# A change to a kernel

A Trainium2 kernel in Tile. Each change is traced through the code before it is run; then its result is given, and at the end why.

## The inputs

From the reference program:

~~~python
D_MODEL = 1024
BATCH = 1
SEQ = 256
DEPTH = 2
N_MIXERS = 2
HEAD_DIM = 64
N_HEADS = D_MODEL // HEAD_DIM
ATTN_WIDTH = N_HEADS * HEAD_DIM
ROPE_THETA = 10000.0
NORM_EPS = 1e-6
NSA_KV_HEADS = 2
NSA_GROUP = N_HEADS // NSA_KV_HEADS
NSA_KV_WIDTH = NSA_KV_HEADS * HEAD_DIM
NSA_BRANCHES = 3
CMP_LEN = 32
CMP_STRIDE = 16
CMP_HIDDEN = 256
SLC_LEN = 64
SLC_TOP = 16
WIN_LEN = 512
NSA_IN = ATTN_WIDTH + 6 * NSA_KV_WIDTH + ATTN_WIDTH + NSA_BRANCHES * N_HEADS
SLC_Q_BLOCK = 32
WIN_Q_BLOCK = 128
DIL_PATTERNS = ((128, 1), (512, 4), (2048, 16))
DIL_GROUP_HEADS = (N_HEADS - 2 * (N_HEADS // 3), N_HEADS // 3, N_HEADS // 3)
DIL_IN = 4 * ATTN_WIDTH
DIL_Q_BLOCK = 32
CHUNK = 64
Q_BLOCK = 128
NEG_INF = -1e30
LN_EPS = 1e-5
RMS_EPS = 1e-6
MLA_HEADS = 8
MLA_Q_RANK = 384
MLA_KV_RANK = 256
MLA_NOPE = 64
MLA_ROPE = 32
MLA_V = 64
SWA_HEADS = 8
SWA_KV_HEADS = 2
SWA_WINDOW = 128
SWA_LEFT_CHUNKS = SWA_WINDOW // CHUNK
FOX_HEADS = 8
CK_HEADS = 8
CK_LEFT_CHUNKS = 8
def setup_inputs(seed=0):
    out = dict(first_inputs(seed))
    for name, value in second_inputs(seed + 1).items():
        if name != "x":
            out[name + "_2"] = value
    return out
def setup_inputs(seed=0):
    import zlib
    import numpy as np
    out = dict(_drawn_inputs(seed))
    spreads = {}
    factors = {'norm_g': 4.83,
     'ada_b': 4.11,
     'nsa_pe_k': 8.0,
     'nsa_pe_v': 8.0,
     'nsa_ck_w1': 3.87,
     'nsa_ck_w2': 3.81,
     'ab_q_norm_2': 8.0,
     'ab_kv_norm_2': 8.0,
     'ab_sinks_2': 8.0,
     'cd_rel_bias_2': 7.991}
    for name, (base, spread) in spreads.items():
        noise = np.random.default_rng([zlib.crc32(name.encode()), seed]).standard_normal(out[name].shape)
        drawn = base * np.exp(spread * noise) if base else spread * noise
        out[name] = jnp.asarray(drawn.astype(out[name].dtype))
    for name, factor in factors.items():
        out[name] = (out[name] * factor).astype(out[name].dtype)
    return out
~~~

## The kernel

This version passes the check below. Parts that the changes do not touch are left out, as marked.

~~~python
from contextlib import ExitStack, nullcontext
import numpy as np
import concourse.bass as bass
import concourse.tile as tile
from concourse import mybir
from concourse._compat import with_exitstack
F32 = mybir.dt.float32
F32R = mybir.dt.float32r
BF = mybir.dt.bfloat16
AF = mybir.ActivationFunctionType
ALU = mybir.AluOpType
AX = mybir.AxisListType
PSUM = bass.MemoryType.PSUM
D = 1024
DFF = 2816
NCMP = 15
ALPHA = float(4.0 ** 0.25)
MASKED = -1e30
SINK, HEAD, ATTN = 300, 60, 1200
UNIT, RAW, NB = 1024, 5, 8
LOWS = 1
ARAW = 3
GATE = 1
PH = (((0, 0), (1, 0), (0, 1), (1, 1)), ((0, 0), (0, 1), (1, 0), (1, 1)))
USEGATE = 1
# ... lines 26 to 31 stand in the diff
ONACT = ((1, 1),)
C_TRI, C_COSQ, C_SINQ, C_COSK, C_SINK = 0, 128, 256, 384, 512
C_MCOS, C_MSIN, C_CADD, C_C01, C_BLK = 640, 704, 768, 798, 828
C_SWQ = 836
C_N = 840
def host_consts():
    f = np.float32
    ident = np.eye(128, dtype=f)
    c = np.zeros((128, C_N), f)
    i = np.arange(128)
    c[:, C_TRI:C_TRI + 128] = (i[:, None] <= i[None, :])
    t = np.arange(256, dtype=f)
    def table(half, inv):
# ... lines 45 to 51 left out
    def put(o, a):
        n = a.shape[1]
        for b in range(2):
            c[:, o + b * n:o + (b + 1) * n] = a[b * 128:(b + 1) * 128]
    put(C_COSQ, cos * f(0.125))
    put(C_SINQ, sin * f(0.125))
# ... lines 58 to 61 left out
    end = 16 * np.arange(NCMP) + 31
    ok = end[None, :] <= np.arange(256)[:, None]
    put(C_CADD, np.where(ok, f(0), f(MASKED)).astype(f))
    put(C_C01, ok.astype(f))
    for h in range(8):
        c[h * NCMP:(h + 1) * NCMP, C_BLK + h] = 1
# ... lines 68 to 82 left out
    return ident, c, m
# ... lines 84 to 86 left out
def body(ctx: ExitStack, tc: tile.TileContext, A: dict, out: bass.AP, stop=None):
    nc = tc.nc
    pe, act, dve, pool = nc.tensor, nc.scalar, nc.vector, nc.gpsimd
    cp = ctx.enter_context(tc.tile_pool(name="cp", bufs=1))
    wp = ctx.enter_context(tc.tile_pool(name="wp", bufs=1))
    ap_ = ctx.enter_context(tc.tile_pool(name="act", bufs=1))
    pp = ctx.enter_context(tc.tile_pool(name="psum", bufs=1, space=PSUM))
    count = [0]
    def nm(s):
        count[0] += 1
        return f"{s}{count[0]}"
    def first(n):
        return tc.high_priority(offset=n)
    banks, turn = {}, {}
    def assign(**kinds):
        banks.clear()
        banks.update(kinds)
    def ps(kind):
        b = banks[kind]
        i = turn.get(kind, 0)
        turn[kind] = i + 1
        return pp.tile([128, 512], F32, tag=f"b{b[i % len(b)]}", name=nm("ps"))
    ident = cp.tile([128, 128], F32, name="ident")
    nc.sync.dma_start(ident, A["k_ident"])
    x = [ap_.tile([128, D], F32, name=f"x{b}") for b in range(2)]
    for b in range(2):
        nc.sync.dma_start(x[b], A["x"][0, b * 128:(b + 1) * 128, :])
    ccol = cp.tile([128, 8], F32, name="ccol")
    nc.sync.dma_start(ccol, A["c_col"])
    gcol = cp.tile([128, 8], F32, name="gcol")
    nc.sync.dma_start(gcol, A["g_col"])
    bcol = cp.tile([128, 16], F32, name="bcol")
    nc.sync.dma_start(bcol, A["b_col"])
# ... lines 120 to 124 left out
    cc = cp.tile([128, C_N], F32, name="cc")
    mask = cp.tile([128, 1536], BF, name="mask")
    identb = cp.tile([128, 128], BF, name="identb")
    dve.tensor_copy(identb, ident)
    def wide(name):
        return ap_.tile([128, D], F32, tag="bc", bufs=5, name=nm(name))
# ... lines 131 to 148 left out
    def opened(name):
        cm = tc.tile_pool(name=name, bufs=1)
        return cm, cm.__enter__()
    def closed(cm):
        cm.__exit__(None, None, None)
    specs, made = [], []
    state = {"next": 0, "live": 0, "gate": None, "hold": False}
# ... lines 156 to 159 left out
    def spec_cols(W, nk, groups):
        for cols in groups:
            step = UNIT // sum(b - a for a, b in cols)
            for k0 in range(0, nk, step):
                spec(W, k0, min(step, nk - k0), cols)
    def raw_tile():
        return wp.tile([128, UNIT], F32, tag="wraw", bufs=RAW, name=nm("wr"))
    def make():
        W, k0, nk, cols = specs[len(made)]
# ... lines 169 to 183 left out
    def get(n):
        state["live"] += n
        state["next"] += n
        pump()
        return made[state["next"] - n:state["next"]]
    def done(n):
        state["live"] -= n
        pump()
    def mm3(p, xt, k, w, kw, c, start, stop):
        products(p, [(xt, k, w, kw)], c, start, stop)
    def products(p, terms, c, start=True, stop=True, after=None):
        n = len(terms)
        for t0 in range(0, n, LOWS):
            group = range(t0, min(t0 + LOWS, n))
            for t in group:
                xt, k, w, kw = terms[t]
                pe.matmul(p, lhsT=xt[0][:, k, :], rhs=w[0][:, kw, c], start=start and t == 0, stop=False)
                pe.matmul(p, lhsT=xt[0][:, k, :], rhs=w[1][:, kw, c], start=False, stop=False)
            for t in group:
                xt, k, w, kw = terms[t]
                pe.matmul(p, lhsT=xt[1][:, k, :], rhs=w[0][:, kw, c], start=False, stop=stop and t == n - 1)
                if after is not None:
                    after(t)
    def dense_cols(xts, nk, n, sink, kind="mm"):
        step = UNIT // n
        units = -(-nk // step)
        ws = get(units)
        for tok in range(2):
            p = ps(kind)[:, :n]
            products(p, [(xts[tok], k, ws[k // step], k % step) for k in range(nk)], slice(0, n),
                     after=lambda k: tok and (k % step == step - 1 or k == nk - 1) and done(1))
            with first(SINK):
                sink(tok, p)
    xh = ap_.tile([128, 8, 256], F32R, name="xh")
    xl = ap_.tile([128, 8, 256], F32R, name="xl")
    def xt_tiles(tok):
        return tuple(t[:, :, tok * 128:(tok + 1) * 128] for t in (xh, xl))
    def dense_T(n, sink, kind="mm"):
        ws = get(4)
        for pair in range(n // 256):
            p = ps(kind)
            for c in range(2):
                cols = slice(pair * 256 + c * 128, pair * 256 + c * 128 + 128)
                o = p[:, c * 256:(c + 1) * 256]
                for k in range(8):
# ... lines 229 to 232 left out
                    if pair == n // 256 - 1 and c and k % 2:
                        done(1)
            with first(SINK):
                sink(pair, p)
    def to_T(src, n, xt, k0):
        p = ps("pt")
        for i in range(n):
            pe.transpose(p[:, i * 128:(i + 1) * 128], src[:, i * 128:(i + 1) * 128], ident)
        v = p[:, :n * 128].rearrange("p (k t) -> p k t", k=n)
        hi, lo = (t[:, k0:k0 + n, :] for t in xt)
        end = act.activation(hi, v, AF.Copy)
        dve.tensor_sub(lo, v, hi.bitcast(F32))
        return end
    def transposes(dst, srcs, eng, width=128):
        p = ps("pt")
        for i, s in enumerate(srcs):
            pe.transpose(p[:width, i * 128:(i + 1) * 128], s, ident)
        v = p[:width, :len(srcs) * 128].rearrange("p (k t) -> p k t", k=len(srcs))
        if eng is act:
            act.activation(dst, v, AF.Copy)
        else:
            dve.tensor_copy(dst, v)
    def blocks(t, n=4):
        return [t[:, i * 128:(i + 1) * 128] for i in range(n)]
    def rstd_of(var, scale, eps):
        v = small(2)
        dve.tensor_scalar(v[:, 0:1], var, scale, eps, op0=ALU.mult, op1=ALU.add)
# ... lines 260 to 265 left out
    def half(h):
        return slice(h * 512, (h + 1) * 512)
    def deepnorm(layer, which, last=False):
        g = row("lg", A[f"ln{which}_g_2"][layer], D)
        b = row("lb", A[f"ln{which}_b_2"][layer], D)
        nxt, stats = [None, None], {}
        def sink(tok, h, p):
            xx = x[tok]
            if h == 0:
                stats[tok] = small(12)
            dve.scalar_tensor_tensor(xx[:, half(h)], xx[:, half(h)], ALPHA, p, op0=ALU.mult, op1=ALU.add)
            dve.bn_stats(stats[tok][:, h * 6:h * 6 + 6], xx[:, half(h)])
            if h == 0:
                return
            mv = small(3)
            dve.bn_aggr(mv[:, 0:2], stats[tok].rearrange("p (c s) -> p c s", c=2))
            r = rstd_of(mv[:, 1:2], 1.0, 1e-5)
            if not last:
                nxt[tok] = xt_tiles(tok)
            for i in range(2):
                c = half(i)
                dve.scalar_tensor_tensor(xx[:, c], xx[:, c], mv[:, 0:1], g[:, c], op0=ALU.subtract, op1=ALU.mult)
                dve.scalar_tensor_tensor(xx[:, c], xx[:, c], r, b[:, c], op0=ALU.mult, op1=ALU.add)
                if last:
                    nc.sync.dma_start(out[0, tok * 128:(tok + 1) * 128, c], xx[:, c])
                else:
                    end = to_T(xx[:, c], 4, nxt[tok], i * 4)
                    if i == GATE:
                        gate = end
            return None if last else gate
        return sink, nxt
    def gated(tok, h, p, g, tp):
        t = tp.tile([128, 512], F32, tag="qq", bufs=2, name=nm("yt"))
        dve.tensor_mul(t, p, g[:, half(h)])
        dve.tensor_add(x[tok][:, half(h)], x[tok][:, half(h)], t)
    def halves_sumsq(tok, h, s):
        act.activation(junk[:, half(h)], x[tok][:, half(h)], AF.Square, accum_out=s[:, h:h + 1])
# ... lines 303 to 305 left out
    def release():
        state["hold"] = False
        if not HOLD:
            state["gate"] = None
        pump()
        state["gate"] = None
    def project_out(xts, sink):
        ws = []
        for tok, h in ((0, 0), (1, 0), (0, 1), (1, 1)):
            if tok == 0:
                ws += get(4)
            p = ps("y")
            state["hold"] = tok + h == 2
            products(p, [(xts[tok], k, ws[h * 4 + k // 2], k % 2) for k in range(8)], slice(0, 512),
                     after=lambda k: tok and k % 2 and done(1))
            with first(SINK):
                end = sink(tok, h, p)
# ... lines 323 to 351 stand in the diff
        if len(dst.shape) == 4:
            c = dst.shape[2]
            t1 = t1[:, :, None, :].to_broadcast([128, H, c, 2 * hd])
            t2 = t2[:, :, None, :].to_broadcast([128, H, c, 2 * hd])
        (pool if n == 512 else dve).tensor_add(dst, t1, t2)
    BLOCKS = ((0, 128), (128, 384))
    def scores(qT, kT, masks=None):
        p = ps("s")
        for tok, (c0, c1) in enumerate(BLOCKS):
            pe.matmul(p[:, c0:c1], lhsT=qT(tok), rhs=kT[:, :c1 - c0], start=True, stop=masks is None)
            if masks is not None:
                l, r, a, b = masks(tok)
                pe.matmul(p[:, c0 + a:c0 + b], lhsT=l, rhs=r, start=False, stop=True)
        return p
    def shifted(s, added, n2, tp, scale=1.0):
        e = tp.tile([128, 384], F32, tag="e", bufs=4, name=nm("e"))
        for i, (c0, c1) in enumerate(BLOCKS):
            state["dve"] = dve.tensor_tensor_reduce(out=e[:, c0:c1], in0=s[:, c0:c1], in1=added[:, 256 - (c1 - c0):], scale=-scale,
                                     scalar=3e38, op0=ALU.add, op1=ALU.min, accum_out=n2[:, i:i + 1])
        return e
    def exps(e, n2, den):
        for i, (c0, c1) in enumerate(BLOCKS):
            act.activation(e[:, c0:c1], e[:, c0:c1], AF.Exp, bias=n2[:, i:i + 1], scale=-1.0, accum_out=den[:, i:i + 1])
        return e
    def av(e, v, o, c0, start, eng, tp, stop=True):
        p = ps("pt")
        for i in range(3):
            pe.transpose(p[:, i * 128:(i + 1) * 128], e[:, i * 128:(i + 1) * 128], ident)
        t = tp.tile([128, 384], F32, tag="eT", bufs=3, name=nm("eT"))
        if eng is act:
            act.activation(t, p[:, :384], AF.Copy)
        else:
            dve.tensor_copy(t, p[:, :384])
        pe.matmul(o[0][:, c0:c0 + 64], lhsT=t[:, 0:128], rhs=v(0), start=start, stop=stop)
        pe.matmul(o[1][:, c0:c0 + 64], lhsT=t[:, 128:256], rhs=v(0), start=start, stop=False)
        pe.matmul(o[1][:, c0:c0 + 64], lhsT=t[:, 256:384], rhs=v(1), start=False, stop=stop)
    windows = [mask[:, i * 256:(i + 1) * 256] for i in range(3)]
    alibi, causal, chunks = (mask[:, a:a + 256] for a in (768, 1024, 1280))
    def chunk_masks(tok):
        return identb, mask[:, 1472:1536], tok * 128 + 64, tok * 128 + 128
    def by_head(t):
        return t.rearrange("p (h d) -> p h d", h=8)
    def close_heads(o, den, oxt, k0, tp):
        rd = tp.tile([128, 8, 2], F32, tag="rd", bufs=2, name=nm("rd"))
        dve.reciprocal(rd, den)
        for tok in range(2):
            t = tp.tile([128, 512], F32, tag="mix", bufs=2, name=nm("mix"))
# ... lines 399 to 405 stand in the diff
        for k0 in order:
            for cols in out_groups:
                for k in range(2):
                    spec(W, k0 + 2 * k, 2, cols[0:1])
    w_nsa, w_dil = A["nsa_w_in"][0], A["dil_w_in"][0]
    w_ab, w_cd = A["ab_w_in_2"][0], A["cd_w_in_2"][0]
    out_groups = [[(0, 512)], [(512, 1024)]]
# ... lines 413 to 423 stand in the diff
    spec_cols(A["ab_w_uq_2"][0], 3, [[(0, 384)], [(384, 768)]])
    spec_cols(A["ab_w_ukv_2"][0], 2, [[(0, 512)], [(512, 1024)]])
    spec_halves(A["ab_w_out_2"][0], (4, 0))
    ffn_groups = [(0, 256)] + [(a, a + 512) for a in range(256, DFF, 512)]
    def spec_ffn(layer):
        wg, wu, wd = A["ffn_w_gate_2"][layer], A["ffn_w_up_2"][layer], A["ffn_w_down_2"][layer]
        def down(g):
            for k in range(ffn_groups[g][0] // 128, ffn_groups[g][1] // 128):
                spec(wd, k, 1, [(0, D)])
        for g, cols in enumerate(ffn_groups):
            spec_cols(wg, 8, [[cols]])
            spec_cols(wu, 8, [[cols]])
# ... lines 436 to 439 left out
    spec_cols(w_cd, 8, [[(0, 512)], [(512, 1024)], [(1024, 1280)], [(1280, 1544)],
                        [(1544, 2056)], [(2056, 2568)], [(2568, 3080)]])
    spec_halves(A["cd_w_out_2"][0], (0, 4))
    spec_ffn(1)
    hc = cp.tile([128, 8], F32, name="hc")
    cs = cp.tile([128, 8], F32, name="cs")
    act.activation(hc, ccol, AF.Tanh, scale=0.5)
    dve.scalar_tensor_tensor(hc, hc, 1.0, ccol, op0=ALU.add, op1=ALU.mult)
    dve.tensor_scalar(cs, hc, 0.5, None, op0=ALU.mult)
    dve.tensor_scalar(bcol[:, 8:16], bcol[:, 8:16], 1.0, None, op0=ALU.add)
    arow = {}
    def ada_rows(rows, new, ahead):
        items = [(r, h, u) for r in rows for h in range(2) for u in range(4)]
        raws, at = [], {"i": 0}
        def load():
            if len(raws) < len(items):
                (name, layer, col), h, u = items[len(raws)]
                raws.append(new().rearrange("p (k n) -> p k n", k=2))
                nc.sync.dma_start(raws[-1], A["ada_w"][layer, u * 256:(u + 1) * 256, col + h * 512:col + h * 512 + 512]
                                  .rearrange("(k p) n -> p k n", p=128))
        def step(after=None):
# ... lines 461 to 465 left out
            if h == 0 and u == 0:
                arow[name] = wide("arow")
                at["b"] = row("ab", A["ada_b"][layer, col:col + D], D)
                at["g"] = row("g1", A["norm_g"][layer], D) if name == "scale" else None
            if u == 0:
                at["ac"] = wp.tile([128, 512], F32, tag="aacc", bufs=2, name=nm("ac"))
            ac, raw = at["ac"], raws[i]
            with behind(after):
                for j in range(2):
                    k = u * 2 + j
                    if k == 0:
                        dve.tensor_scalar(ac, raw[:, j, :], cs[:, k:k + 1], None, op0=ALU.mult)
                    else:
                        dve.scalar_tensor_tensor(ac, raw[:, j, :], cs[:, k:k + 1], ac, op0=ALU.mult, op1=ALU.add)
# ... lines 480 to 482 left out
            p = ps("pt")
            pe.matmul(p, lhsT=ones, rhs=ac, start=True, stop=True)
            dst, br = arow[name][:, half(h)], at["b"][:, half(h)]
            if at["g"] is None:
                dve.tensor_add(dst, p, br)
            else:
                dve.scalar_tensor_tensor(dst, p, 1.0, br, op0=ALU.add, op1=ALU.add)
                dve.tensor_mul(dst, dst, at["g"][:, half(h)])
        for _ in range(ahead):
            load()
        return step
    assign(mm=[0, 1, 2, 3, 4, 5], pt=[6, 7])
    cmN, np_ = opened("nsa")
    xt = [xt_tiles(0), xt_tiles(1)]
    kT = np_.tile([128, 4, 256], F32, name="kT")
    vS = np_.tile([128, 2, 128], F32, name="vS")
    vW = np_.tile([128, 2, 128], F32, name="vW")
    gates = np_.tile([128, 2, 48], F32, name="gates")
    peT = np_.tile([128, 2, 16], F32, name="peT")
    w2k = np_.tile([128, 2, 128], F32, name="w2k")
    w2v = np_.tile([128, 2, 64], F32, name="w2v")
# ... lines 504 to 510 stand in the diff
    xnT = a0.tile([128, 8, 256], F32, name="xnT")
    for tok in range(2):
        r = rms_rstd(x[tok], D)
        xn = wide("xn")
        act.activation(xn, x[tok], AF.Copy, scale=r)
        for h in range(2):
            transposes(xnT[:, h * 4:h * 4 + 4, tok * 128:(tok + 1) * 128], blocks(xn[:, half(h)]), act if h else dve)
    accp = [ps("mm") for _ in range(6)]
    raws = {}
    def load(k):
        raws[k] = []
        for u in range(2):
            raw = raw_tile().rearrange("p (k n) -> p k n", k=4)
            for j in range(2):
                nc.sync.dma_start(raw[:, :, j * 128:(j + 1) * 128],
                                  A["ada_w"][0, u * 512:(u + 1) * 512, j * D + k * 128:j * D + (k + 1) * 128]
# ... lines 527 to 530 left out
    def modulate(k):
        r = raws[k]
        ac = [a0.tile([128, 256], F32, tag="aacc", bufs=4, name=nm("ac")) for _ in range(2)]
        for i in range(2):
            if i < HACT:
                act.activation(ac[i], r[i], AF.Copy, scale=cs[:, i:i + 1])
            else:
                dve.tensor_scalar(ac[i], r[i], cs[:, i:i + 1], None, op0=ALU.mult)
        for j in range(2, 8):
            dve.scalar_tensor_tensor(ac[j % 2], r[j], cs[:, j:j + 1], ac[j % 2], op0=ALU.mult, op1=ALU.add)
        p = ps("pt")
        for i in range(2):
            c = slice(i * 128, (i + 1) * 128)
# ... lines 544 to 548 left out
        hk = a0.tile([128, 256], F32, tag="hk", bufs=2, name=nm("hk"))
        act.activation(hk, xnT[:, k, :], AF.Identity, scale=ab[:, 1:2], bias=ab[:, 0:1])
        for tok in range(2):
            c = slice(tok * 128, (tok + 1) * 128)
            act.activation(xt[tok][0][:, k, :], hk[:, c], AF.Copy)
            dve.tensor_sub(xt[tok][1][:, k, :], hk[:, c], xt[tok][0][:, k, :].bitcast(F32))
    def multiply(k):
        state["next"] += 2
        w = made[state["next"] - 2:state["next"]]
        for gi, (i, c) in enumerate(((0, slice(0, 384)), (0, slice(384, 816)), (1, slice(0, 512)))):
            for tok in range(2):
                mm3(accp[gi * 2 + tok][:, :c.stop - c.start], xt[tok], k, w[i], 0, c, k == 0, k == 7)
    load(0)
    for k in range(8):
        if k < 7:
            load(k + 1)
        with first(HEAD):
# ... lines 566 to 568 left out
    with behind(state["dma"] if CONSTS < 2 else None):
        nc.sync.dma_start(cc, A["k_cc"])
    pump()
    with behind(state["dma"] if CONSTS == 0 else None):
        load_masks()
        nc.sync.dma_start(peT, A["pe_T"])
        for j in range(2):
            nc.sync.dma_start(w2k[:, :, j * 64:(j + 1) * 64], A["nsa_ck_w2"][0].rearrange("(k p) n -> p k n", p=128))
        nc.sync.dma_start(w2v, A["nsa_cv_w2"][0].rearrange("(k p) n -> p k n", p=128))
    multiply(7)
    closed(cmA)
    cmB, pB = opened("nsaB")
    blk = [(pB.tile([128, 16, 30], F32R, name=f"blkh{m}"), pB.tile([128, 16, 30], F32R, name=f"blkl{m}")) for m in range(2)]
    cmK, pK = opened("nsaK")
    kvT = pK.tile([128, 4, 256], F32, name="kvT")
    with first(ATTN):
        pool.tensor_copy(cmask, cc[:, C_CADD:C_CADD + 2 * NCMP].rearrange("p (t n) -> p t n", t=2))
        for tok in range(2):
            dup = pK.tile([128, 4, 2, 64], F32, tag="kvd", bufs=2, name=nm("kvd"))
            act.activation(dup, accp[tok][:, :256].rearrange("p (a d) -> p a d", a=4)[:, :, None, :].to_broadcast([128, 4, 2, 64]), AF.Copy)
            p = ps("pt")
            for i in range(4):
                pe.transpose(p[:, i * 128:(i + 1) * 128], dup[:, i].rearrange("p a d -> p (a d)"), ident)
            v = p.rearrange("p (k t) -> p k t", k=4)
            dve.tensor_copy(kvT[0:64, :, tok * 128:(tok + 1) * 128], v[0:64])
            act.activation(kvT[64:128, :, max(tok * 128 - 1, 0):tok * 128 + 127], v[64:128, :, 1 - tok:], AF.Copy)
        for m in range(2):
            f = pK.tile([128, 16, 30], F32, tag="blk", bufs=2, name=nm("blk"))
            hi, lo = blk[m]
            for g in range(2):
                src = kvT[:, 2 * m + g, 0:1]
                src = bass.AP(tensor=src.tensor, offset=src.offset, ap=[list(src.ap[0]), [2, 16], [16, NCMP]])
                dve.tensor_add(f[:, :, g * NCMP:(g + 1) * NCMP], src, peT[:, m, :, None].to_broadcast([128, 16, NCMP]))
            act.activation(hi, f, AF.Copy)
            dve.tensor_sub(lo, f, hi.bitcast(F32))
    closed(cmK)
    cmQ, pQ = opened("nsaQ")
    def k_side(p, tok, a, b, i):
        r = pQ.tile([128, 2, 2, 64], F32, tag="kd", bufs=2, name=nm("kd"))
        rope(r, p[:, a:b].rearrange("p (g d) -> p g d", g=2), 2, 32, tab(C_COSK, tok, 64), tab(C_SINK, tok, 64), pQ)
        transposes(kT[:, 2 * i:2 * i + 2, tok * 128:(tok + 1) * 128],
                   [r[:, g].rearrange("p a d -> p (a d)") for g in range(2)], act)
    def q_side(tok, g, p):
# ... lines 612 to 618 stand in the diff
        for tok in range(2):
            q_side(tok, 1, accp[4 + tok])
        for tok in range(2):
            k_side(accp[tok], tok, 256, 384, 0)
            p = accp[2 + tok]
            act.activation(vS[:, tok, :], p[:, 0:128], AF.Copy)
            k_side(p, tok, 128, 256, 1)
# ... lines 626 to 634 stand in the diff
            w, l = ws[j // 4], blk[m]
            for i, (a, b) in enumerate(((0, 0), (0, 1), (1, 0))):
# ... lines 637 to 671 stand in the diff
            c = slice(pr * 30, (pr + 1) * 30)
# ... lines 673 to 679 stand in the diff
        act.activation(s, s, AF.Exp)
        if tok == 0:
            dve.tensor_mul(s, s, tab(C_C01, tok, NCMP)[:, None, :].to_broadcast([128, 8, NCMP]))
        dve.tensor_reduce(d8, s, axis=AX.X, op=ALU.add)
        if tok == 0:
            dve.tensor_scalar(d8, d8, 1.0, None, op0=ALU.max)
        dve.reciprocal(d8, d8)
        dve.tensor_mul(d8, d8, gates[:, tok, :].rearrange("p (h b) -> p h b", b=3)[:, g * 8:(g + 1) * 8, 0])
        dve.tensor_mul(s, s, d8[:, :, None].to_broadcast([128, 8, NCMP]))
        pT = ps("pt")
        pe.transpose(pT[:120, :128], s.rearrange("p h n -> p (h n)"), ident)
        t = pC.tile([128, 128], F32, tag="cT", bufs=4, name=nm("cT"))
# ... lines 692 to 698 stand in the diff
        es = []
        for br in range(2):
            s = scores(lambda tok: qr[tok][g][hs, hh // 2, :], kT[hs, 2 * br + g, :])
            n2 = small(2)
            es.append(exps(shifted(s, causal, n2, pC), n2, den[:, 2 * br:2 * br + 2]))
        dve.reciprocal(rd, den)
        h = g * 8 + hh
        dve.tensor_mul(rd.rearrange("p (b t) -> p b t", b=2), rd.rearrange("p (b t) -> p b t", b=2),
                       gates[:, :, h * 3 + 1:h * 3 + 3].rearrange("p t b -> p b t"))
        for br in range(2):
            e, vv = es[br], (vS, vW)[br]
            for i, (c0, c1) in enumerate(BLOCKS):
                r = rd[:, 2 * br + i:2 * br + i + 1]
                if (br, i) in ONACT:
# ... lines 713 to 748 stand in the diff
    def nsa_out(tok, h, p):
        gated(tok, h, p, arow["gate0"], pC)
        halves_sumsq(tok, h, ssq[tok])
        if h:
            s = small(1)
            dve.tensor_add(s, ssq[tok][:, 0:1], ssq[tok][:, 1:2])
            r = rstd_of(s, 1.0 / D, 1e-6)
            xt[tok] = xt_tiles(tok)
            for i in range(2):
                t = pC.tile([128, 512], F32, tag="qq", bufs=2, name=nm("yt"))
                dve.scalar_tensor_tensor(t, x[tok][:, half(i)], r, arow["scale"][:, half(i)], op0=ALU.mult, op1=ALU.mult)
                dve.tensor_add(t, t, arow["shift"][:, half(i)])
                end = to_T(t, 4, xt[tok], i * 4)
# ... lines 762 to 768 stand in the diff
        return finish()
    assign(mm=[0, 1], s=[2, 3], pt=[4, 5], o=[6, 7])
    with tc.tile_pool(name="dil", bufs=1) as dp:
        qT = dp.tile([128, 8, 256], F32, name="qT")
        kT = dp.tile([128, 8, 256], F32, name="kT")
        v = dp.tile([128, 2, D], F32, name="v")
        zs = [dp.tile([128, D], F32, name=f"dz{t}") for t in range(2)]
        oz = [dp.tile([128, D], F32, name=f"do{t}") for t in range(2)]
        nmx = dp.tile([128, 16, 2], F32, name="nmx")
        den = dp.tile([128, 16, 2], F32, name="den")
        ada = ada_rows((("gate1", 1, 2 * D),), lambda: wide("ar"), 2)
        def qk_sink(dst, i, cosn, sinn, eng):
            def sink(tok, p):
                qq = dp.tile([128, 512], F32, tag="qq", bufs=2, name=nm("qq"))
                rope(by_head(qq), by_head(p), 8, 32, tab(cosn, tok, 64), tab(sinn, tok, 64), dp)
                transposes(dst[:, i * 4:i * 4 + 4, tok * 128:(tok + 1) * 128], blocks(qq), eng)
            return sink
        def v_sink(i):
            return lambda tok, p: act.activation(v[:, tok, half(i)], p, AF.Copy)
        def z_sink(i):
            return lambda tok, p: silu2(p, zs[tok][:, half(i)], dp)
        def dil_heads(g):
            o = [ps("o"), ps("o")]
            for hh in range(8):
                h = g * 8 + hh
                hs = slice((h % 2) * 64, (h % 2) * 64 + 64)
# ... lines 795 to 797 left out
                av(e, lambda b: v[:, b, h * 64:(h + 1) * 64], o, hh * 64, True, (act, dve)[hh % 2], dp)
                ada(state["dve"] if PACE else None)
            rd = dp.tile([128, 8, 2], F32, tag="rd", bufs=2, name=nm("rd"))
            dve.reciprocal(rd, den[:, g * 8:(g + 1) * 8, :])
            for tok in range(2):
                dve.tensor_mul(by_head(oz[tok][:, half(g)]), by_head(o[tok]), rd[:, :, tok:tok + 1].to_broadcast([128, 8, 64]))
        for i in range(2):
            dense_cols(xt, 8, 512, qk_sink(qT, i, C_COSQ, C_SINQ, act))
            dense_cols(xt, 8, 512, qk_sink(kT, i, C_COSK, C_SINK, act))
            dense_cols(xt, 8, 512, v_sink(i))
        for i in range(2):
            dense_cols(xt, 8, 512, z_sink(i))
        with first(ATTN):
            dil_heads(0)
            dil_heads(1)
            oxt = [None, None]
            parts = ((0, 6), (6, 11), (11, 16))
            for tok in range(2):
                nmin, w, sg = small(1), dp.tile([128, 16], F32, tag="w16", bufs=2, name=nm("w16")), small(4)
                dve.tensor_reduce(nmin, nmx[:, :, tok], axis=AX.X, op=ALU.min)
                act.activation(w, nmx[:, :, tok], AF.Exp, bias=nmin, scale=-1.0)
# ... lines 819 to 825 left out
                for i, (a, b) in enumerate(parts):
                    c = slice(a * 64, b * 64)
                    dve.scalar_tensor_tensor(oz[tok][:, c], oz[tok][:, c], sg[:, i:i + 1], zs[tok][:, c], op0=ALU.mult, op1=ALU.mult)
                oxt[tok] = xt_tiles(tok)
                for h in range(2):
                    to_T(oz[tok][:, half(h)], 4, oxt[tok], h * 4)
        assign(y=[0, 1, 2, 3], pt=[6, 7])
        xt = [None, None]
        fg = row("fg", A["final_g"], D)
        ssq = [small(2) for _ in range(2)]
        def dil_out(tok, h, p):
# ... lines 837 to 840 left out
            if h:
# ... lines 842 to 844 left out
                xt[tok] = xt_tiles(tok)
                for i in range(2):
                    c = half(i)
                    dve.scalar_tensor_tensor(x[tok][:, c], x[tok][:, c], r, fg[:, c], op0=ALU.mult, op1=ALU.mult)
                    end = to_T(x[tok][:, c], 4, xt[tok], i * 4)
                    if i == GATE:
                        gate = end
                return gate
        project_out(oxt, dil_out)
    if stop in ("dil", "dil0"):
        return finish()
    def ffn(layer, xt, last):
        assign(d=[0, 1, 2, 3], gu=[4, 5, 6], pt=[7])
        with tc.tile_pool(name=f"ffn{layer}", bufs=1) as fp:
            sink, nxt = deepnorm(layer, 2, last)
            acc = [[ps("d"), ps("d")] for _ in range(2)]
            def down(parts, sink=None):
                ks = [(hid, k - ffn_groups[g][0] // 128, k) for hid, g in parts
                      for k in range(*(c // 128 for c in ffn_groups[g]))]
                ws = get(len(ks))
                for tok in range(2):
                    for h in range(2):
# ... lines 867 to 871 left out
                        if sink is not None:
                            with first(SINK):
                                end = sink(tok, h, acc[tok][h])
# ... lines 875 to 882 left out
                hid = [fp.tile([128, 4, 256], F32R, tag="hh", bufs=2, name=nm("hh")),
                       fp.tile([128, 4, 256], F32R, tag="hl", bufs=2, name=nm("hl"))]
# ... lines 885 to 913 left out
    assign(mm=[0, 1], s=[2, 3], pt=[4, 5], o=[6, 7])
    with tc.tile_pool(name="ab", bufs=1) as bp:
# ... lines 916 to 950 left out
        def uq_sink(i):
            def sink(tok, p):
                t = stage("mq")[:, :384].rearrange("p (h d) -> p h d", h=4)
                p4 = p.rearrange("p (h d) -> p h d", h=4)
                act.activation(t[:, :, :64], p4[:, :, :64], AF.Copy)
                rope(t[:, :, 64:96], p4[:, :, 64:96], 4, 16, tab(C_MCOS, tok, 32), tab(C_MSIN, tok, 32), bp)
                transposes(qT[tok][:96, i * 4:i * 4 + 4, :], [t[:, j, :] for j in range(4)], act, 96)
            return sink
        def ukv_sink(i):
            def sink(tok, p):
                t = stage("mk")[:, :384].rearrange("p (h d) -> p h d", h=4)
                p4 = p.rearrange("p (h d) -> p h d", h=4)
                act.activation(t[:, :, :64], p4[:, :, :64], AF.Copy)
                dve.tensor_copy(v[:, tok, i * 4:i * 4 + 4, :], p4[:, :, 64:128])
                dve.tensor_copy(t[:, :, 64:96], krs[tok].to_broadcast([128, 4, 32]))
                transposes(kT[:96, i * 4:i * 4 + 4, tok * 128:(tok + 1) * 128], [t[:, j, :] for j in range(4)], act, 96)
# ... lines 967 to 975 left out
        oxt = [xt_tiles(0), xt_tiles(1)]
# ... lines 977 to 1000 left out
        assign(y=[0, 1, 2, 3], pt=[6, 7])
        sink, xt = deepnorm(0, 1)
# ... lines 1003 to 1005 left out
    xt = ffn(0, xt, False)
    if stop == "ffn0":
        return finish()
    assign(mm=[0, 1], s=[2, 3], pt=[4, 5], o=[6, 7])
    with tc.tile_pool(name="cd", bufs=1) as dp:
# ... lines 1011 to 1038 left out
            c = ps("pt")
# ... lines 1040 to 1057 left out
        oxt = [xt_tiles(0), xt_tiles(1)]
# ... lines 1059 to 1078 left out
        assign(y=[0, 1, 2, 3], pt=[6, 7])
        sink, xt = deepnorm(1, 1)
# ... lines 1081 to 1114 left out
~~~

## The check

Each version is built for the chip and then run in the instruction-level simulator with its race detector on. The run must end, and the outputs must be finite and agree with the reference within bounds. A version can fail by a data race, a semaphore race, a deadlock, NaN or inf, wrong values, a read of memory that it has not written, or a refusal by the build. The simulator fills memory that was never written with NaN and refuses most reads of bytes that still belong to an earlier tile. Tile gives a tile its slot at its first write; tiles of one tag take their slots in the order in which the code first writes them, while other ready work may be reordered; a deadlock over slots is found when the kernel is built. The race detector takes semaphore waits and drains, with what follows from them, as order. Queue order serves between TensorE's matmuls and transposes, except in the row-tile case below; on another engine it does not order a compute instruction's write after an earlier compute instruction's read, whatever the distance. It also counts as data races, when nothing orders them, two engines on one PSUM bank and 32-partition quadrant, reads included; two matmuls from different row tiles of one tiling mode into one bank and quadrant; and two Pool instructions in which different Q7 cores both read or both write the same 16 partitions, the cores being counted from each operand's start partition. A wait on an engine's compute instruction covers its earlier compute instructions. Most reads of SBUF or PSUM bytes last written under another tensor's name are refused, padding included.

## Change 1, to the kernel above

~~~diff
--- before.py
+++ after.py
@@ -26,6 +26,10 @@
 HOLD = 1
 CONSTS = 2
 HACT = 2
+KPR, CPR = 300, 60
+ADAS = (2, 2)
+NB1 = dict(mm=[0], c=[0], s=[1, 2, 3], pt=[6, 7], o=[4, 5])
+NB2 = dict(y=[0, 1, 3, 2], s=[1, 2], pt=[6, 7], o=[4, 5])
 CMPAT = 1
 LAST2 = 0
 PACE = True
@@ -323,29 +327,35 @@
             if h:
                 state["gate"] = end
         release()
+    def half_products(xts, accs, k0, passes, sink=None):
+        ws = get(4)
+        for tok, h in passes:
+            state["hold"] = sink is not None and tok == 1
+            products(accs[tok][h], [(xts[tok], k0 + k, ws[h * 2 + k // 2], k % 2) for k in range(4)], slice(0, 512),
+                     start=sink is None, stop=sink is not None, after=lambda k: tok and k % 2 and done(1))
+            if sink is not None:
+                with first(SINK):
+                    gate = sink(tok, h, accs[tok][h])
+                if h:
+                    state["gate"] = gate
+        if sink is not None:
+            release()
     def project_halves(xts, sink, order):
         accs = [[ps("y"), ps("y")] for _ in range(2)]
-        for k0 in order:
-            end = k0 == order[1]
-            ws = get(4)
-            for a, b in PH[end]:
-                tok, h = (a, b)
-                state["hold"] = end and tok == 1
-                products(accs[tok][h], [(xts[tok], k0 + k, ws[h * 2 + k // 2], k % 2) for k in range(4)], slice(0, 512),
-                         start=not end, stop=end, after=lambda k: tok and k % 2 and done(1))
-                if end:
-                    with first(SINK):
-                        gate = sink(tok, h, accs[tok][h])
-                    if h:
-                        state["gate"] = gate
-        release()
+        half_products(xts, accs, order[0], ((0, 0), (1, 0), (0, 1), (1, 1)))
+        half_products(xts, accs, order[1], ((0, 0), (0, 1), (1, 0), (1, 1)), sink)
     def tab(o, tok, n):
         return cc[:, o + tok * n:o + (tok + 1) * n]
     def rope(dst, src, H, hd, cos, sin, tp):
         n = H * 2 * hd
         b = 2 if n < 512 else 1
-        t1 = tp.tile([128, n], F32, tag=f"rt{n}a", bufs=b, name=nm("rt")).rearrange("p (h d) -> p h d", h=H)
-        t2 = tp.tile([128, n], F32, tag=f"rt{n}b", bufs=b, name=nm("rt")).rearrange("p (h d) -> p h d", h=H)
+        if tp is None:
+            t = wide("rt")
+            t1, t2 = t[:, :n], t[:, 512:512 + n]
+        else:
+            t1 = tp.tile([128, n], F32, tag=f"rt{n}a", bufs=b, name=nm("rt"))
+            t2 = tp.tile([128, n], F32, tag=f"rt{n}b", bufs=b, name=nm("rt"))
+        t1, t2 = (t.rearrange("p (h d) -> p h d", h=H) for t in (t1, t2))
         dve.tensor_mul(t1, src, cos[:, None, :].to_broadcast([128, H, 2 * hd]))
         dve.tensor_mul(t2[:, :, :hd], src[:, :, hd:], sin[:, None, :hd].to_broadcast([128, H, hd]))
         dve.tensor_mul(t2[:, :, hd:], src[:, :, :hd], sin[:, None, hd:].to_broadcast([128, H, hd]))
@@ -399,7 +409,7 @@
             dve.tensor_mul(by_head(t), by_head(o[tok]), rd[:, :, tok:tok + 1].to_broadcast([128, 8, 64]))
             to_T(t, 4, oxt[tok], k0)
     def silu2(p, dst, tp):
-        t = tp.tile([128, 512], F32, tag="th", bufs=1, name=nm("th"))[:p.shape[0], :p.shape[1]]
+        t = dst if tp is None else tp.tile([128, 512], F32, tag="th", bufs=1, name=nm("th"))[:p.shape[0], :p.shape[1]]
         act.activation(t, p, AF.Tanh, scale=0.5)
         dve.scalar_tensor_tensor(dst, t, 1.0, p, op0=ALU.add, op1=ALU.mult)
     def spec_halves(W, order):
@@ -413,11 +423,11 @@
     for k in range(8):
         spec(w_nsa, k, 1, [(1024, 1792), (2816, 2864)])
         spec(w_nsa, k, 1, [(512, 1024)])
-    spec_cols(w_nsa, 8, [[(0, 512)]])
     spec_cols(A["nsa_ck_w1"][0], 16, [[(0, 256)]])
+    spec_cols(w_nsa, 8, [[(0, 512)], [(2304, 2816)]])
     spec_cols(A["nsa_cv_w1"][0], 16, [[(0, 256)]])
-    spec_cols(w_nsa, 8, [[(2304, 2816)], [(1792, 2304)]])
-    spec_cols(A["nsa_w_out"][0], 8, out_groups)
+    spec_cols(w_nsa, 8, [[(1792, 2304)]])
+    spec_halves(A["nsa_w_out"][0], (4, 0))
     spec_cols(w_dil, 8, [[(a, a + 512)] for a in (0, 1024, 2048, 512, 1536, 2560, 3072, 3584)])
     spec_cols(A["dil_w_out"][0], 8, out_groups)
     spec_cols(w_ab, 8, [[(0, 384)], [(384, 672)], [(672, 1184)], [(1184, 1440)]])
@@ -504,7 +514,7 @@
     cmask = np_.tile([128, 2, NCMP], BF, name="cmask")
     kbd = [np_.tile([128, 30], F32, name=f"kbd{g}") for g in range(2)]
     vbd = [np_.tile([128, 8, 64], F32, name=f"vbd{g}") for g in range(2)]
-    qp = [[np_.tile([128, 4, 128], F32, name=f"qp{t}{g}") for g in range(2)] for t in range(2)]
+    qp = [[None, None], [None, None]]
     qr = [[np_.tile([128, 4, 128], F32, name=f"qr{t}{g}") for g in range(2)] for t in range(2)]
     zs = [np_.tile([128, D], F32, name=f"zs{t}") for t in range(2)]
     cmA, a0 = opened("ada0")
@@ -612,7 +622,8 @@
         t = wide("q")
         qf, qq = t[:, :512], t[:, 512:]
         act.activation(qf, p, AF.Copy)
-        rope(by_head(qq), by_head(qf), 8, 32, tab(C_COSQ, tok, 64), tab(C_SINQ, tok, 64), pQ)
+        rope(by_head(qq), by_head(qf), 8, 32, tab(C_COSQ, tok, 64), tab(C_SINQ, tok, 64), None)
+        qp[tok][g] = np_.tile([128, 4, 128], F32, tag=f"qp{tok}", bufs=1, name=nm("qp"))
         transposes(qp[tok][g], blocks(qf), act)
         transposes(qr[tok][g], blocks(qq), dve)
     with first(SINK):
@@ -626,9 +637,12 @@
             act.activation(vW[:, tok, :], p[:, 256:384], AF.Copy)
             act.activation(gates[:, tok, :], p[:, 384:432], AF.Tanh, scale=0.5)
         dve.tensor_scalar(gates, gates, 1.0, 0.25, op0=ALU.add, op1=ALU.mult)
-    assign(mm=[4, 5], c=[2, 3], pt=[6, 7])
-    dense_cols(xt, 8, 512, lambda tok, p: q_side(tok, 0, p))
-    def compress(m, tp):
+    closed(cmQ)
+    cmC, pC = opened("nsaC")
+    assign(**NB1)
+    def spare(n):
+        return pC.tile([128, 384], F32, tag="e", bufs=4, name=nm("e"))[:, :n]
+    def compress(m):
         ws = get(4)
         p = ps("c")
         for j in range(16):
@@ -637,35 +651,37 @@
                 pe.matmul(p[:30, :256], lhsT=l[a][:, j, :], rhs=w[b][:, j % 4, :],
                           start=j == 0 and i == 0, stop=j == 15 and i == 2)
         done(4)
-        h2 = tp.tile([128, 256], F32, tag="h2", bufs=1, name=nm("h2"))
-        silu2(p[:30, :256], h2[:30], tp)
-        hT = tp.tile([128, 2, 30], F32, tag="hT", bufs=2, name=nm("hT"))
-        p = ps("pt")
-        for j in range(2):
-            pe.transpose(p[:, j * 30:(j + 1) * 30], h2[:30, j * 128:(j + 1) * 128], ident[:30, :30])
-        act.activation(hT, p[:, :60].rearrange("p (j n) -> p j n", j=2), AF.Copy, scale=0.5)
+        with first(CPR):
+            h2 = spare(256)
+            silu2(p[:30, :256], h2[:30], None)
+            hT = pC.tile([128, 2, 30], F32, tag="hT", bufs=2, name=nm("hT"))
+            p = ps("pt")
+            for j in range(2):
+                pe.transpose(p[:, j * 30:(j + 1) * 30], h2[:30, j * 128:(j + 1) * 128], ident[:30, :30])
+            act.activation(hT, p[:, :60].rearrange("p (j n) -> p j n", j=2), AF.Copy, scale=0.5)
         return hT
-    hT = compress(0, pQ)
-    p = ps("c")
-    for j in range(2):
-        pe.matmul(p[:, :30], lhsT=w2k[:, j, :], rhs=hT[:, j, :], start=j == 0, stop=j == 1)
-    for g in range(2):
-        dve.memset(kbd[g], 0.0)
-        for s in range(2):
-            h = slice(s * 64, s * 64 + 64)
-            act.activation(kbd[g][h, s * NCMP:(s + 1) * NCMP], p[h, g * NCMP:(g + 1) * NCMP], AF.Copy, scale=0.125)
-    hT = compress(1, pQ)
-    for g in range(2):
-        p = ps("c")
-        rep = pQ.tile([128, 2, 8, NCMP], F32, tag="rep", bufs=2, name=nm("rep"))
-        for j in range(2):
-            act.activation(rep[:, j], hT[:, j, None, g * NCMP:(g + 1) * NCMP].to_broadcast([128, 8, NCMP]), AF.Copy)
-            pe.matmul(p[:120, :64], lhsT=rep[:, j].rearrange("p a n -> p (a n)"), rhs=w2v[:, j, :], start=j == 0, stop=j == 1)
-        dve.tensor_mul(vbd[g][:120], p[:120, None, :64].to_broadcast([120, 8, 64]),
-                       cc[:120, C_BLK:C_BLK + 8, None].to_broadcast([120, 8, 64]))
-    closed(cmQ)
-    closed(cmB)
-    cmC, pC = opened("nsaC")
+    def keys():
+        hT = compress(0)
+        with first(CPR):
+            p = ps("pt")
+            for j in range(2):
+                pe.matmul(p[:, :30], lhsT=w2k[:, j, :], rhs=hT[:, j, :], start=j == 0, stop=j == 1)
+            for g in range(2):
+                dve.memset(kbd[g], 0.0)
+                for s in range(2):
+                    h = slice(s * 64, s * 64 + 64)
+                    act.activation(kbd[g][h, s * NCMP:(s + 1) * NCMP], p[h, g * NCMP:(g + 1) * NCMP], AF.Copy, scale=0.125)
+    def values():
+        hT = compress(1)
+        with first(CPR):
+            for g in range(2):
+                p = ps("pt")
+                rep = spare(240).rearrange("p (j a n) -> p j a n", j=2, a=8)
+                for j in range(2):
+                    act.activation(rep[:, j], hT[:, j, None, g * NCMP:(g + 1) * NCMP].to_broadcast([128, 8, NCMP]), AF.Copy)
+                    pe.matmul(p[:120, :64], lhsT=rep[:, j].rearrange("p a n -> p (a n)"), rhs=w2v[:, j, :], start=j == 0, stop=j == 1)
+                dve.tensor_mul(vbd[g][:120], p[:120, None, :64].to_broadcast([120, 8, 64]),
+                               cc[:120, C_BLK:C_BLK + 8, None].to_broadcast([120, 8, 64]))
     def cmp_probs(tok, g):
         p = ps("s")
         for pr in range(4):
@@ -673,7 +689,7 @@
             pe.matmul(p[:, c], lhsT=qp[tok][g][:, pr, :], rhs=kbd[g], start=True, stop=False)
             pe.matmul(p[:, c], lhsT=identb, rhs=cmask[:, tok, None, :].to_broadcast([128, 2, NCMP]), start=False, stop=True)
         p3 = p[:, :120].rearrange("p (h n) -> p h n", h=8)
-        s = pC.tile([128, 8, NCMP], F32, tag="cs", bufs=2, name=nm("cs"))
+        s = spare(8 * NCMP).rearrange("p (h n) -> p h n", h=8)
         m8, d8 = small(8), small(8)
         dve.tensor_reduce(m8, p3, axis=AX.X, op=ALU.max, negate=True)
         dve.tensor_add(s, p3, m8[:, :, None].to_broadcast([128, 8, NCMP]))
@@ -692,7 +708,7 @@
         act.activation(t[:120], pT[:120, :128], AF.Copy)
         return t
     def cmp_part(t, g, o):
-        pe.matmul(o, lhsT=t[:120], rhs=vbd[g][:120].rearrange("p h d -> p (h d)"), start=True, stop=False)
+        pe.matmul(o, lhsT=t[:120], rhs=vbd[g][:120].rearrange("p h d -> p (h d)"), start=False, stop=True)
     def nsa_head(g, hh, o):
         hs = slice((hh % 2) * 64, (hh % 2) * 64 + 64)
         den, rd = small(4), small(4)
@@ -713,36 +729,45 @@
                     act.activation(e[:, c0:c1], e[:, c0:c1], AF.Copy, scale=r)
                 else:
                     dve.tensor_scalar(e[:, c0:c1], e[:, c0:c1], r, None, op0=ALU.mult)
-            av(e, lambda b: vv[:, b, g * 64:(g + 1) * 64], o, hh * 64, False, act, pC, stop=hh == 7 and br == 1)
+            av(e, lambda b: vv[:, b, g * 64:(g + 1) * 64], o, hh * 64, False, act, pC, stop=False)
     oxt = [None, None]
     ada = ada_rows((("gate0", 0, 2 * D), ("scale", 1, D), ("shift", 1, 0)),
                    lambda: pC.tile([128, D], F32, tag="araw", bufs=ARAW, name=nm("ar")), ARAW)
-    assign(mm=[0], s=[1, 2, 3], pt=[4, 5], o=[6, 7])
-    with first(ATTN):
-        probs = [cmp_probs(tok, 1) for tok in range(2)]
-    for g in (1, 0):
-        o = [ps("o"), ps("o")]
-        dense_cols(xt, 8, 512, lambda tok, p: silu2(p, zs[tok][:, half(g)], pC))
+    def nsa_group(g):
         with first(ATTN):
+            o = [ps("o"), ps("o")]
             for tok in range(2):
-                cmp_part(probs[tok], g, o[tok])
+                pe.matmul(o[tok], lhsT=identb, rhs=mask[:, None, 1024:1152].to_broadcast([128, 4, 128]), start=True, stop=False)
             for hh in range(8):
                 nsa_head(g, hh, o)
-                for _ in range(2):
+                for _ in range(ADAS[1 - g]):
                     ada(state["dve"])
-                if g and hh == CMPAT:
-                    probs = [cmp_probs(tok, 0) for tok in range(2)]
             for tok in range(2):
+                cmp_part(probs[g][tok], g, o[tok])
                 dve.tensor_mul(zs[tok][:, half(g)], o[tok], zs[tok][:, half(g)])
-                if g == 1:
-                    continue
-                oxt[tok] = xt_tiles(tok)
-                for h in range(2):
-                    to_T(zs[tok][:, half(h)], 4, oxt[tok], h * 4)
+                to_T(zs[tok][:, half(g)], 4, oxt[tok], g * 4)
+    def z_sink(g):
+        return lambda tok, p: silu2(p, zs[tok][:, half(g)], None)
+    probs = [None, None]
+    with first(KPR):
+        keys()
+        probs[1] = [cmp_probs(tok, 1) for tok in range(2)]
+    dense_cols(xt, 8, 512, lambda tok, p: q_side(tok, 0, p))
+    dense_cols(xt, 8, 512, z_sink(1))
+    probs[0] = [cmp_probs(tok, 0) for tok in range(2)]
+    values()
+    dense_cols(xt, 8, 512, z_sink(0))
+    oxt = [xt_tiles(0), xt_tiles(1)]
+    nsa_group(1)
+    assign(**NB2)
+    accs = [[ps("y"), ps("y")] for _ in range(2)]
+    half_products(oxt, accs, 4, ((0, 0), (1, 0), (0, 1), (1, 1)))
+    nsa_group(0)
     for _ in range(24):
         ada()
     closed(cmC)
-    assign(y=[0, 1, 2, 3], pt=[6, 7])
+    closed(cmB)
+    assign(pt=[6, 7])
     xt = [None, None]
     cmC, pC = opened("nsaD")
     ssq = [small(2) for _ in range(2)]
@@ -762,7 +787,7 @@
                 if i == GATE:
                     gate = end
             return gate
-    project_out(oxt, nsa_out)
+    half_products(oxt, accs, 0, ((0, 0), (0, 1), (1, 0), (1, 1)), nsa_out)
     closed(cmC)
     closed(cmN)
     if stop == "nsa":
~~~

### Trace

1. The diff, in order.
- Constants: `KPR, CPR`, `ADAS = (2, 2)`, bank maps `NB1`, `NB2`.
- `half_products` split out of `project_halves`; accumulators now come from the caller.
- `rope`: with `tp is None`, `t1`/`t2` are halves of one `wide` tile (tag `bc`, 5 buffers).
- `silu2`: with `tp is None`, tanh is written into `dst`.
- Specs: order of the nsa weights; `nsa_w_out` through `spec_halves(..., (4, 0))`.
- `qp`: four fixed tiles become tags `qp0`, `qp1`, one buffer each, made in `q_side`.
- `compress`, `keys`, `values`: moved into pool `nsaC`, scratch from `spare` (tag `e`, 4 buffers), PSUM kinds `c` and `pt`. `blk` (pool `nsaB`) lives until after `nsaC`.
- `cmp_probs` scratch from `spare`; `cmp_part` now closes the group; `av` never stops.
- Attention becomes `nsa_group(g)`, opened by a matmul of `identb` with `mask[:, None, 1024:1152]`. The first half of the output projection stands between the two groups; the second half runs with `nsa_out`.

2. `half_products` under `project_halves`. For `order[0]`, passes (0,0),(1,0),(0,1),(1,1), `start=True`, `stop=False`, no sink; for `order[1]`, passes (0,0),(0,1),(1,0),(1,1), `start=False`, `stop=True`, with the sink. `PH[0]` and `PH[1]` are the same lists. The four `get(4)` units are indexed `h * 2 + k // 2`: h=0 takes 0,1, h=1 takes 2,3. `done(1)` fires for tok=1 at k=1 and 3 for each h: four in all. The old loop agrees, so this closes.

3. Are weights consumed in spec order? `ck_w1` is 256 wide: 4 k-tiles a unit, 16 k, 4 units, taken by `keys()`. Then `(0,512)`, 4 units, taken by the q `dense_cols`. `(2304,2816)` is z half 1, taken by `z_sink(1)`. `cv_w1`, 4 units, goes to `values()`, `(1792,2304)` to `z_sink(0)`. `spec_halves` with (4,0) yields k0=4 columns 0:512 for k 4-5 and 6-7, then columns 512:1024, then k0=0: the order of the two `half_products` calls. Closed.

4. `rope` with `wide`: n=512, so `t[:, :512]` and `t[:, 512:1024]` are disjoint. All 512 columns of `t1`, and both halves of each head of `t2`, are written before `pool.tensor_add`. Operands are in SBUF. `silu2` in place: ScalarE writes `dst`, then VectorE reads the same elements it writes, elementwise, with `p` the only PSUM input. Tile orders the two engines. Closed.

5. `qp`: `q_side(0,1)` and `q_side(1,1)` write the g=1 tiles; `cmp_probs(tok, 1)` reads them inside `with first(KPR)`, before the q `dense_cols` writes the g=0 tiles of the same tags. The g=0 tile waits for the g=1 release, which needs `kbd` and the compression, and nothing that depends on the g=0 tile. `cmp_probs(tok, 0)` comes after its writes. No cycle there. Closed.

6. `spare`, 4 slots of tag `e`: `keys` uses `h2` briefly; `cmp_probs` uses `s`, done once transposed into `cT`; `values` uses `h2` and two `rep`. `cT` has 4 buffers and four such tiles exist in all. `h2[:30]` is the written part and the transpose reads `h2[:30, ...]`. Of `rep`, columns 0:240 are written and read. Closed.

7. The seed matmul: `mask[:, 1024:1152]` is the first 128 columns of `causal`. `scores` for token block 1 gives keys 0..255, and `shifted` adds the whole mask there, while block 0 takes `added[:, 128:]`. The first 128 columns therefore cover keys always visible to block 1, so they should be zero; the lines that fill the mask are left out. Given zeros, `start=True` writes 0 over 4x128 columns on all partitions, and every later `av` and `cmp_part` matmul with `start=False` accumulates. The PSUM page of the Trainium skill says that such a matmul adds where the bit is set, and the seed set it across the bank. Closed as far as printed lines go.

8. Banks during `NB1`. `mm` and `c` are bank 0, `s` banks 1,2,3, `pt` 6,7, `o` 4,5. `accp[0..5]` held 0..5; their last readers are in the `first(SINK)` block, before any of these. The q and z sinks release bank 0 after each token block. In `nsa_group(1)` the `o` tiles take 4 and 5, released after `dve.tensor_mul(zs..., o[tok], ...)`. `scores` rotates through 1,2,3, each freed once `shifted` has read it. This part runs through.

9. Banks during `NB2`: `y=[0, 1, 3, 2]`, `s=[1, 2]`, `pt=[6, 7]`, `o=[4, 5]`. Do `y` and `s` overlap in lifetime? No earlier printed use of kind `y` exists before this point, so turns are 0..3: `accs[0][0]` is b0, `accs[0][1]` b1, `accs[1][0]` b3, `accs[1][1]` b2. Whatever the starting turn, four successive turns cover banks 0,1,2,3. `pp` has `bufs=1`, so each tag has one slot.
- `half_products(oxt, accs, 4, ...)` passes (0,0),(1,0),(0,1),(1,1): first writes take b0, b3, b1, b2. With `sink=None` nothing reads them and the groups stay open.
- Their next accesses are in `half_products(oxt, accs, 0, ..., nsa_out)`, after `nsa_group(0)`. So the slots are released only after those matmuls and the `gated` read of each.
- `nsa_group(0)`: `nsa_head(0, 0, o)`, branch 0, calls `scores`, whose `ps("s")` is tag b1 or b2. The first matmul into `p` needs that slot. All 16 `scores` of this group alternate between b1 and b2, so none avoids them.

10. Could the scheduler escape by placing the scores earlier? `with first(ATTN)` raises their priority, but tiles of one tag are first written in code order: `accs[0][1]` is written in code before any score of group 0, likewise `accs[1][1]` on b2. So the score tile must wait for the accumulator's release. Following that:
- release of b1 needs pass (0,1) of the second `half_products`, reading `oxt[0]` at k 0..3;
- those are written by `to_T(zs[0][:, half(0)], 4, oxt[0], 0)` in `nsa_group(0)`, and program order makes the matmul depend on that write;
- that write needs `zs[tok]` multiplied by `o[tok]`, complete only after eight `nsa_head(0, hh, o)` calls;
- each head needs `e` from `shifted(scores(...))`, whose PSUM tile needs b1 or b2.
The cycle is closed on every schedule. By count: 4 (`y`) + 2 (`s`) + 2 (`pt`) + 2 (`o`) is 10 tags wanted at once, and only 8 exist.

11. Remaining places. Pool closing is `cmC`, then `cmB`, last in first out. `to_T(..., oxt[tok], g * 4)` writes k 4..7 for g=1, matching k0=4. Writing `oxt` into `xh`/`xl` follows in code all reads of `xt` by the z projections, so Tile orders it. `qp` shrinks by 4 KiB while `blk` (four tiles of 1920 bytes) stays alive beside `nsaC`; the full total cannot be formed, as other tiles are left out. No illegal operand was seen: the Pool `tensor_add` works on SBUF, and each matmul writes at most 512 fp32.

12. Weighing. The one certain fault is in step 9: banks 1 and 2 hold open projection accumulators while group 0 of attention needs them for scores. It does not become a bank race or a stale read, because Tile withholds the slot. The scheduler runs out of ready work while the kernel is built. An earlier space refusal is possible but nothing printed supports one. The forecast is a slot deadlock.

Verdict before the run: it deadlocks (chance of passing: 3 in 100).

### Result

The version deadlocked.

~~~text
DeadlockException: Deadlock detected!
Tile ar457_2007 (needed by I-2008, InstDMACopy from kernel.py::468) is waiting for a slot of tag 'araw' of pool 'nsaC' (bufs=3); all of that tag's slots are held by ar406_1801, ar419_1849, ar420_1853.
Tile ps444_1959 (needed by I-1960, InstMatmult from kernel.py::371) is waiting for a slot of tag 'b1' of pool 'psum' (bufs=1); all of that tag's slots are held by ps425_1878.
Tile ps447_1968 (needed by I-1969, InstMatmult from kernel.py::371) is waiting for a slot of tag 'b2' of pool 'psum' (bufs=1); all of that tag's slots are held by ps427_1880.
Tile wr592_2584 (needed by I-2585, InstDMACopy from kernel.py::177) is waiting for a slot of tag 'wraw' of pool 'wp' (bufs=5); all of that tag's slots are held by wr569_2485, wr572_2491, wr575_2497, wr578_2503, wr589_2572.
If the tiles on a line above must be live at the same time, raise bufs= for their tag or give some of them another tag.
  line 1136, in kernel: with tile.TileContext(nc, schedule_with_timeline_sim=True) as tc:
~~~

## Trying a fix

Steps 9 and 10 found this: ps444_1959 and ps447_1968 are group 0 scores on b1 and b2, held by open accumulators ps425_1878 and ps427_1880. The `araw` and `wraw` waits likely follow. `NB2` must give four `y`, two `o`, `s` and `pt` separate banks.

~~~diff
--- before.py
+++ after.py
@@ -30,5 +30,5 @@
 ADAS = (2, 2)
 NB1 = dict(mm=[0], c=[0], s=[1, 2, 3], pt=[6, 7], o=[4, 5])
-NB2 = dict(y=[0, 1, 3, 2], s=[1, 2], pt=[6, 7], o=[4, 5])
+NB2 = dict(y=[0, 1, 3, 2], s=[6], pt=[7], o=[4, 5])
 CMPAT = 1
 LAST2 = 0
~~~

The four open accumulators keep banks 0 to 3, `o` keeps 4 and 5, scores take 6 and transposes 7: eight tags for eight banks. A score tile is freed by `shifted`, a `pt` tile by its copy or sum, and neither needs a second tile of its kind. Left over are faults that the deadlock hid: the seed's zeros, a race, or a wait in left-out lines around `araw` and the weights. None shows in print, so a pass is likely. Chance of passing: 82 in 100.

The patched version passed the check.

The run confirms that separate banks cure the slot cycle, all four accumulators staying open across group 0; the patched version was not run on a chip. Group 0 gives up the alternation of two score banks and two transpose banks. "must give" separate banks is too strong for `s` and `pt`: their tiles are short-lived and could share. A `to_T` tile is freed only after `dve.tensor_sub`. The patch leaves `ARAW` and `RAW` as they are and passes, so neither the `araw` nor the `wraw` wait needed more slots; how each follows from the score wait rests partly on left-out lines.

## Why change 1 failed

Tile gives a tile the slot of a one-slot tag only after the earlier tile's last use, and a tag's tiles are first written in code order. An accumulator left open across a phase therefore blocks each later tile of its tag, and the wait is a cycle if that phase's output needs such a tile and the accumulator's last use needs that output. Before the change `y` was assigned banks 0 to 3 only after both attention groups, so no projection accumulator was open during scores.

On a chip. The build stops while the instructions are being ordered, so no program exists and nothing reaches a chip.

The trace in hindsight. The forecast reached the real cause: steps 9 and 10 decided the case, and the run of the patched version bears them out. The count that ends step 10 is too strong: two `s` and two `pt` tags are a rotation, not tags that must all be held at once, as the patch's one of each shows. The deadlock rests on the cycle, not on the count. Step 7 rested on left-out mask lines. The patched version keeps that seed matmul and passes, so its effect on the values is settled for this check. Step 11 left the space total open; the patched version, with the same SBUF tiles, fits.

To carry over. When a change leaves accumulation groups open across another phase, list the PSUM tags each kind holds at that moment, and check that no tile which the phase's output needs waits for a tag whose slots are all held by groups whose closing matmul or last read needs that output.
